# A change to a kernel

A Trainium2 kernel in raw Bass. Each change is traced through the code before it is run; then its result is given, and at the end why.

## The inputs

From the reference program:

~~~python
D_MODEL = 1024
BATCH = 1
SEQ = 512
DEPTH = 2
DEC_BATCH = 8
DEC_SEQ = 1
PAST_LEN = 1024
PAGE_SIZE = 128
HEAD_DIM = 64
H_RET = 8
H_SB = 8
RET_WIDTH = H_RET * HEAD_DIM
SB_WIDTH = H_SB * HEAD_DIM
IN0_WIDTH = 4 * RET_WIDTH + 4 * SB_WIDTH
RET_CHUNK = 128
ROPE_BASE = 10000.0
Q_BLOCK = 128
H_NSA = 16
G_NSA = 2
HPG = H_NSA // G_NSA
NSA_WIDTH = H_NSA * HEAD_DIM
KV_WIDTH = G_NSA * HEAD_DIM
IN1_SIZES = (NSA_WIDTH, KV_WIDTH, KV_WIDTH, KV_WIDTH, KV_WIDTH, KV_WIDTH, KV_WIDTH, NSA_WIDTH, 3 * H_NSA)
IN1_WIDTH = NSA_WIDTH * 2 + KV_WIDTH * 6 + 3 * H_NSA
CMP_BLOCK = 32
SEL_BLOCK = 64
TOP_N = 16
WINDOW = 512
FORCE_BONUS = 1000.0
NEG_INF = -1e30
EPS = 1e-6
kernel_name = 'hybrid_retention_stickbreak_nsa_step'
~~~

The reference program's inputs, by name, type and shape:

~~~text
x_prompt: float32 [1, 512, 1024]
x_sample: float32 [8, 1, 1024]
state_ret: float32 [8, 8, 64, 64]
cache_sb_k: float32 [80, 128, 8, 64]
cache_sb_v: float32 [80, 128, 8, 64]
cache_cmp_k: float32 [80, 128, 2, 64]
cache_cmp_v: float32 [80, 128, 2, 64]
cache_sel_k: float32 [80, 128, 2, 64]
cache_sel_v: float32 [80, 128, 2, 64]
cache_win_k: float32 [8, 512, 2, 64]
cache_win_v: float32 [8, 512, 2, 64]
page_table: int32 [8, 8]
norm0_g: float32 [1024]
w_in0: float32 [1024, 4096]
ret_gn_g: float32 [8, 64]
sb_qn_g: float32 [64]
sb_kn_g: float32 [64]
w_out0: float32 [1024, 1024]
norm1_g: float32 [1024]
w_in1: float32 [1024, 2864]
nsa_qn_g: float32 [64]
cmp_kn_g: float32 [64]
sel_kn_g: float32 [64]
win_kn_g: float32 [64]
cmp_pe: float32 [32, 64]
w_cmp_k: float32 [32, 64, 64]
w_cmp_v: float32 [32, 64, 64]
w_out1: float32 [1024, 1024]
~~~

## The kernel

This version passes the check below. Parts that the changes do not touch are left out, as marked.

~~~python
import math
from contextlib import ExitStack, contextmanager
import numpy as np
import concourse.bass as bass
from concourse import mybir
F32 = mybir.dt.float32
I32 = mybir.dt.int32
ALU = mybir.AluOpType
ACT = mybir.ActivationFunctionType
AX = mybir.AxisListType
P = 128
D = 1024
KT = D // P
SEQ = 512
NT = SEQ // P
NB = 8
PAST = 1024
PAGE = 128
NPG = PAST // PAGE
DH = 64
H = 8
HW = H * DH
NHP = H // 2
CH = 512
W0 = 8 * HW
W1 = 2864
HN = 16
G = 2
HPG = HN // G
CB = 32
NCB = PAST // CB
NPB = SEQ // CB
NSB = PAST // 64
EPS = 1e-6
NEG = -1e30
SCALE = DH ** -0.5
SQ, SK, SV, SG, RQ, RK, RV, RG = range(8)
SECTION = [(i + 4) % 8 for i in range(8)]
AUX = [("ident", P), ("tri_neg", P), ("ones_neg", P), ("strict", P), ("strict_neg", P),
# ... lines 40 to 46 left out
AT = {}
# ... lines 48 to 51 left out
NAUX = _n
def constants():
    f = np.float32
    c = np.zeros((P, NAUX), f)
    def put(name, a):
        a = np.asarray(a, f)
        lo, hi = AT[name]
        c[:a.shape[0], lo:hi] = a.reshape(a.shape[0], -1)
    i = np.arange(P)
    row, col = i[:, None], i[None, :]
# ... lines 62 to 75 left out
    put("gamma", np.exp(lg[head]))
    half = DH // 2
    inv = (10000.0 ** (-np.arange(half, dtype=f) / half)).astype(f)
    pos = np.concatenate([np.arange(SEQ), np.full(P, PAST)]).reshape(NT + 1, P).T.astype(f)
    ang = pos[:, :, None] * inv
    put("cosine", np.concatenate([np.cos(ang), np.cos(ang)], -1))
    put("sine", np.concatenate([-np.sin(ang), np.sin(ang)], -1))
    put("half_ones", (row // DH == np.arange(2)[None, :]))
    put("mean_ones", (row // DH == col // DH) / DH)
    put("own_head", (np.arange(H)[:, None] == np.arange(HW)[None, :] // DH))
    put("to_row", np.broadcast_to(np.eye(NB)[None], (NB, NB, NB)))
    put("own_group", ((i[:, None] % HN) // HPG == np.arange(G)[None, :]))
    bg = np.arange(NB * G)
    put("group_sum", ((i[:, None] // HPG) == bg[None, :]))
    put("spread", (bg[:, None] == i[None, :] // HPG))
    put("cmp_own", np.where(i[:, None] // HN == np.arange(NB * NCB)[None, :] // NCB, 0, NEG))
    blk = np.arange(NSB)
    put("forced", np.broadcast_to(1000.0 * ((blk == 0) | (blk == NSB - 1)), (NB * G, NSB)))
    put("block_no", np.broadcast_to(blk + 1.0, (NB * G, NSB)))
    t = np.arange(SEQ).reshape(NT, P).T[:, :, None]
# ... lines 96 to 100 left out
    def __init__(self, eng, sem):
        self.eng, self.sem, self.n, self.base = eng, sem, 0, 0
    def done(self, ins):
        ins.then_inc(self.sem, 1)
        self.n += 1
        self.eng.wait_ge(self.sem, self.base + self.n)
    @contextmanager
    def loop(self, count, steps):
        start = self.n
        with self.eng.Fori(0, count) as i:
            self.base, self.n = i * steps + start, 0
            yield i
            assert self.n == steps, (self.n, steps)
        self.base, self.n = 0, start + count * steps
class Marks:
    def __init__(self, sem, names):
        self.sem, self.names, self.given = sem, names, 0
    def next(self, name):
        assert self.names[self.given] == name, name
        self.given += 1
        return self.sem, 1
    def at(self, name):
        return self.sem, self.names.index(name) + 1
def build(nc, ins, outs):
    with ExitStack() as ctx:
        def sb(name, shape, dt=F32):
            return ctx.enter_context(nc.sbuf_tensor(name, shape, dt))
        def sem(name):
            return ctx.enter_context(nc.semaphore(name))
        def dram(name, shape):
            return nc.dram_tensor(name, shape, F32, kind="Internal").ap()
        ps = ctx.enter_context(nc.psum_tensor("ps", [P, 8, CH], F32))
        z = sb("z", [P, NT + 1, W0])
        wring = sb("wring", [P, 2, KT, CH])
        xres = sb("xres", [P, NT + 1, D])
        aux = sb("consts", [P, NAUX])
        NX, NQ, NPAGES = KT * (SEQ + NB), NB * HW, 4 * HW
        arena = sb("arena", [P, NX + NQ + NPAGES])
        xnT = arena[:, 0:NX].rearrange("p (k n) -> p k n", k=KT)
        qbc = arena[:, NX:NX + NQ].rearrange("p (b c) -> p b c", b=NB)
        pages = arena[:, NX + NQ:].rearrange("p (s c) -> p s c", s=4)
        work = sb("work", [P, 3072])
        S_ret = sb("S_ret", [P, NHP, DH])
        a_st = sb("a_st", [P, HW // NB])
        kqT = sb("kqT", [P, 2 * NHP * NB])
        stats = sb("stats", [P, 96])
        table = sb("table", [1, NB * NPG], I32)
        def cst(name, rows=P):
            lo, hi = AT[name]
            return aux[0:rows, lo:hi]
        def flat(a):
            return a.rearrange("p a b -> p (a b)")
        xflat = flat(xres[:])
# ... lines 154 to 158 left out
        page_loaded = [sem(f"page_loaded{i}") for i in range(4)]
        page_free = sem("page_free")
# ... lines 161 to 169 left out
        sb_staged, sb_turned, sb_T, sb_z, sb_ln, sb_sp, sb_la, sb_masked, sb_a, sb_o, sb_mixed = (
            sem("sb_" + x) for x in ("staged", "turned", "T", "z", "ln", "sp", "la", "masked", "a", "o", "mixed"))
        ds_scores, ds_ln, ds_sp, ds_la, ds_lasum, ds_a, ds_stage, ds_o, ds_om, ds_row, ds_mixed = (
            sem("ds_" + x) for x in ("scores", "ln", "sp", "la", "lasum", "a", "stage", "o", "om", "row", "mixed"))
# ... lines 174 to 183 left out
        P_OFF, PT_OFF = 2864, 3376
        N_CMP = NB * NCB + NPB
# ... lines 186 to 194 left out
        KZ = 2 * SEQ + NPB
# ... lines 196 to 230 left out
        sv_used, sv_sent, sv_row = sem("sv_used"), sem("sv_sent"), sem("sv_row")
        def sec(t, s, r=None):
            return z[0:(r or rows[t]), t, s * HW:(s + 1) * HW]
        def quarters(a, e):
            return [(c // P * 32, c, min(c + P, e)) for c in range(a, e, P)]
        def heads(a):
            return a.rearrange("p (h d) -> p h d", d=DH)
        def bc(a, shape):
            return a.broadcast_to(shape)
        def page_group(eng, name, col, dst, sem_):
            src = ins[name].rearrange("n p g d -> n p (g d)")
            for m in range(4):
                page = eng.value_load(table[0:1, bass.ds(col + m, 1)], min_val=0, max_val=src.shape[0] - 1)
                eng.dma_start(dst[:, m * P:(m + 1) * P].rearrange("p (a c) -> p a c", a=1),
                              src[bass.ds(page, 1)].rearrange("n p c -> p n c")).then_inc(sem_, 16)
        qk_st = xflat[:, 256:256 + 1024]
        qBD = xflat[:, 1280:2304].rearrange("p (a b n) -> p a b n", a=NHP, b=2)
        kT_r = xflat[:, 2304:2816]
        attm = xflat[:, 2816:3840]
        kd = xflat[:, 3840:4352]
        o_tmp = xflat[:, 4352:4864]
        tmp = work[:, 0:512]
        tmp2 = work[:, 512:1024]
        zs = work[:, 1024:1536]
        spz = work[:, 1536:2048]
        tail = work[:, 2048:2560]
        lnz = work[:, 2560:3072]
        A_rs, B_rs = arena[:, NX:NX + 2048], arena[:, NX + 2048:NX + NQ]
        def by_pair(a):
            return a.rearrange("p (b a e) -> p b a e", b=NB, a=NHP)
        with nc.Block() as block:
            @block.sync
            def _(sp):
                sp.dma_start(aux[:], ins["aux"]).then_inc(s_aux, 16)
                x_tiles = ins["x_prompt"].rearrange("b (t p) d -> p (b t) d", p=P)
                x_rows = ins["x_sample"].rearrange("b s d -> (b s) d")
                sp.dma_start(xres[:, 0:NT, :], x_tiles).then_inc(s_x, 16)
# ... lines 268 to 274 left out
                with sp.Fori(0, 2) as i:
                    for u in range(2):
                        sp.wait_ge(mm_done, 10 * i + 5 * (3 + u))
                        sp.dma_start(wring[:, u], w_in0[:, :, bass.ds(i * 2 * CH + u * CH, CH)]).then_inc(w_loaded[u], 16)
                sp.wait_ge(bank_free, 5 + 5 * 7)
                sp.dma_start(d_rv, sec(NT, RV)).then_inc(rv_sent, 16)
                sp.wait_ge(rv_sent, 16)
                sp.wait_ge(ds_scores, 1)
                for u in range(2):
                    half = slice(u * DH, (u + 1) * DH)
                    sp.dma_start(by_pair(A_rs)[half], ins["state_ret"].rearrange("b (a u) d e -> u d b a e", u=2)[u]).then_inc(rs_in, 16)
                    for b in range(NB):
                        row = d_rv.rearrange("b (a u e) -> b u a e", u=2, e=DH)[b, u]
                        sp.dma_start(by_pair(B_rs)[half, b], row.partition_broadcast(DH)).then_inc(rs_in, 16)
                w_out0 = ins["w_out0"].rearrange("(k p) n -> p k n", p=P)
                for u in range(2):
# ... lines 291 to 293 left out
                def store(out, src):
                    sp.dma_start(out, src).then_inc(stored, 16)
                    n_store[0] += 16
# ... lines 297 to 303 left out
                    store(outs["o2"].rearrange("b (a u) d e -> u d (b a) e", u=2)[u], S_ret[u * DH:(u + 1) * DH])
                sp.wait_ge(rs_S, 1)
                for u in range(2):
                    store(outs["o3"].rearrange("b (a u) d e -> u d b a e", u=2)[u], by_pair(A_rs)[u * DH:(u + 1) * DH])
                sp.wait_ge(rs_row, 1)
                sp.dma_start(d_ro.rearrange("u b a e -> u (b a e)"), B_rs[0:2]).then_inc(rs_sent, 16)
                sp.wait_ge(rs_sent, 16)
                for u in range(2):
                    sp.dma_start(B_rs[0:NB, 0:HW].rearrange("b (a u e) -> b a u e", u=2, e=DH)[:, :, u], d_ro[u]).then_inc(rs_back, 16)
                sp.wait_ge(ds_row, 1)
                sp.dma_start(xres[:, 0:NT, :], x_tiles).then_inc(xr_loaded, 16)
                sp.dma_start(xres[0:NB, NT, :], x_rows).then_inc(xr_loaded, 16)
                w_in1 = ins["w_in1"].rearrange("(k p) n -> p k n", p=P)
                for c in range(NC1):
                    n, w = 10 + c, min(CH, W1 - c * CH)
                    sp.wait_ge(mm_done, 5 * (n - 1))
                    sp.dma_start(wring[:, n % 2, :, 0:w], w_in1[:, :, c * CH:c * CH + w]).then_inc(w_loaded[n % 2], 16)
                for k, name in ((18, "cache_win_k"), (19, "cache_win_v")):
                    store(outs[f"o{k}"].rearrange("b s g d -> b (s g d)")[:, 0:511 * G * DH],
# ... lines 323 to 360 left out
            def _(pool):
# ... lines 362 to 365 left out
                def load_pages(cache, before):
                    src = ins[cache].rearrange("n p h d -> n p (h d)")
                    with pool.Fori(0, NB * NPG // 4) as r:
                        for u in range(4):
                            pool.wait_ge(page_free, r * 4 + (before + u + 1))
                            page = pool.value_load(table[0:1, bass.ds(r * 4 + u, 1)], min_val=0, max_val=src.shape[0] - 1)
                            pool.dma_start(pages[:, u:u + 1, :], src[bass.ds(page, 1)].rearrange("n p c -> p n c")
                                           ).then_inc(page_loaded[u], 16)
                load_pages("cache_sb_k", 0)
                with pool.Fori(0, NT) as t:
# ... lines 376 to 387 left out
                for win, loaded, used in (("cache_win_k", sk_loaded, sk_turned), ("cache_win_v", sv_loaded, sv_used)):
                    with pool.Fori(0, NB) as b:
                        pool.wait_ge(used, b * 3 + 3)
                        pool.dma_start(slot1[:, 2].rearrange("p (t c) -> p t c", t=4),
                                       ins[win][bass.ds(b, 1)].rearrange("b (t p) g d -> p (b t) (g d)", p=P)).then_inc(loaded[2], 16)
            kT_s = xflat[:, 1024:1536]
            def q_s(h2):
                return xflat[:, 1536 + h2 * 512:2048 + h2 * 512]
            def sp_s(h2, s):
                off = 2560 + h2 * 1280 + [0, 512, 896, 1152][s]
                return xflat[:, off:off + (NT - s) * P]
            def a_s(h2, s):
                off = RQ * HW + h2 * HW
                return z[:, s, off:off + (NT - s) * P]
            def xk(w):
                return arena[:, 4672 + w * 512:5184 + w * 512]
# ... lines 404 to 406 left out
            def nmax(u):
                return small[:, 16 + u % 8:17 + u % 8]
            def dens(u):
                t, h2, br = units[u]
                c = 32 + 6 * (t % 2) + 2 + 2 * br + h2
                return small[:, c:c + 1]
            units = [(t, h2, br) for t in range(NT) for h2 in range(2) for br in range(2)]
            blocks = [(h2, s) for h2 in range(2) for s in (3, 2, 1, 0)]
            NBK = len(blocks)
            @block.tensor
            def _(pe):
                ident = cst("ident")
                def turn(source, done_sem, ready_sem, free_sem, before):
                    for t in range(NT + 1):
                        n, r = before + t, rows[t]
                        pe.wait_ge(ready_sem, n + 1) if ready_sem is not None else None
                        if t >= 2:
                            pe.wait_ge(free_sem, n - 1)
                        for k in range(KT):
                            b = 4 + 2 * (t % 2) + k // 4
                            mm = pe.transpose(ps[:, b, (k % 4) * P:(k % 4) * P + r], source(t, k), ident[0:r, 0:r])
                        mm.then_inc(done_sem, 1)
# ... lines 429 to 489 left out
                with pe.Fori(0, NHP) as i:
# ... lines 491 to 496 left out
                    def scores(j):
                        h2, s = blocks[j]
                        pe.wait_ge(sb_sp, i * NBK + (j + 1))
                        pe.matmul(ps[:, 2 + j % 2, 0:(NT - s) * P], kT_s[:, s * P:(s + 1) * P], q_s(h2)[:, s * P:SEQ],
                                  start=True, stop=True).then_inc(sb_z, 1)
                    def values(h2):
                        pe.wait_ge(sb_a, i * NBK + (4 * h2 + 6))
                        pe.wait_ge(sb_mixed, i * 2 + (h2 + 1))
                        for t in range(NT):
                            for s in range(t + 1):
                                mm = pe.matmul(ps[:, 6 + h2, t * DH:(t + 1) * DH], a_s(h2, s)[:, (t - s) * P:(t - s + 1) * P],
                                               z[:, s, bass.ds(i * P + (SV * HW + h2 * DH), DH)], start=(s == 0), stop=(s == t))
                        mm.then_inc(sb_o, 1)
                    scores(0)
                    scores(1)
                    for j, (h2, s) in enumerate(blocks):
                        N = (NT - s) * P
                        bank = 4 + j % 2
                        pe.wait_ge(sb_sp, i * NBK + (j + 3))
                        pe.wait_ge(sb_a, i * NBK + (j + 1))
                        pe.matmul(ps[:, bank, 0:N], cst("tri_neg"), sp_s(h2, s), start=True, stop=False)
                        for j2 in range(s + 1, NT):
                            pe.matmul(ps[:, bank, (j2 - s) * P:N], cst("ones_neg"), sp_s(h2, j2), start=False, stop=False)
                        pe.matmul(ps[:, bank, 0:N], kT_s[:, s * P:(s + 1) * P], q_s(h2)[:, s * P:SEQ],
                                  start=False, stop=True).then_inc(sb_la, 1)
                        if j + 2 < NBK:
                            scores(j + 2)
                        if j == 4:
                            values(0)
                    values(1)
                with pe.Fori(0, NB) as b:
                    pe.wait_ge(ds_stage, b + 1)
                    pe.wait_ge(ds_om, b + 1)
                    for j in range(NPG):
                        pe.wait_ge(page_loaded[j % 4], b * 32 + 16 * (NB * NPG // 4 + j // 4 + 1))
                        pe.matmul(ps[0:H, 0, :], a_st[:, j * H:(j + 1) * H], pages[:, j % 4, :],
                                  start=(j == 0), stop=(j == NPG - 1)).then_inc(page_free, 1)
                pe.wait_ge(ds_om, NB + 1)
                for b in range(NB):
                    mm = pe.matmul(ps[0:NB, 1, :], cst("to_row", NB)[:, b * NB:(b + 1) * NB], xflat[0:NB, b * HW:(b + 1) * HW],
                                   start=(b == 0), stop=(b == NB - 1))
                mm.then_inc(ds_row, 1)
                pe.wait_ge(ds_mixed, 1)
                pe.wait_ge(rs_done, 1)
                pe.wait_ge(sb_mixed, H + 2)
                turn(lambda t, k: z[0:rows[t], t, ((RG if k < 4 else SG) * HW + (k % 4) * P):((RG if k < 4 else SG) * HW + (k % 4 + 1) * P)],
                     mix_turned, None, mix_T, 0)
                pe.wait_ge(mix_T, 5)
                for u in range(2):
# ... lines 546 to 600 left out
                with pe.Fori(0, HN // 2) as i:
# ... lines 602 to 612 left out
                    def s1(u):
                        t, h2, br = units[u]
                        N = (t + 1) * P
                        pe.wait_ge(n_p, i * 16 + (u + 1))
                        pe.matmul(ps[:, u % 4, 0:N], qTs[:, t * P:(t + 1) * P], Kz[:, bass.ds(g, 1), h2, br * SEQ:br * SEQ + N],
                                  start=True, stop=True).then_inc(n_s, 1)
                    def turn_p(u):
                        t, h2, br = units[u]
                        pe.wait_ge(n_p, i * 16 + (u + 5))
                        pe.wait_ge(n_pt[br], i * 8 + (u // 2 + 1))
                        for s in range(t + 1):
                            mm = pe.transpose(ps[:, 4 + br, s * P:(s + 1) * P], z[:, u % 4, P_OFF + s * P:P_OFF + (s + 1) * P], ident)
                        mm.then_inc(n_t, 1)
# ... lines 626 to 677 left out
                    def turn_k(q):
                        pe.wait_ge(sk_loaded[q], (b * 64 + 64) if q < 2 else (b * 16 + 16))
                        pe.wait_ge(sk_T, b * 3 + (q + 1))
                        for m in range(4):
                            mm = pe.transpose(ps[:, 4 + q, m * P:(m + 1) * P], slot1[:, q, m * P:(m + 1) * P], ident)
                        mm.then_inc(sk_turned, 1)
# ... lines 684 to 716 left out
            def _(act):
                st = Steps(act, act_step)
                def rsqrt(a, n, sem_, value):
                    st.done(nc.scalar.activation(a, a, ACT.Ln, bias=EPS, scale=1.0 / n))
                    nc.scalar.activation(a, a, ACT.Exp, scale=-0.5).then_inc(sem_, 1)
                    act.wait_ge(sem_, value)
                def norm_x(layer):
                    for t in range(NT + 1):
                        r = rows[t]
                        st.done(nc.scalar.activation(work[0:r, 2 * D:3 * D], xres[0:r, t, :], ACT.Square,
                                                     accum_out=stats[0:r, 80 + t:81 + t]))
                    rsqrt(stats[:, 80:85], D, rstd_x, layer + 1)
                    for t in range(NT + 1):
                        r, n = rows[t], 5 * layer + t
                        if t >= 2:
                            act.wait_ge(xt_summed, n - 1)
                        nc.scalar.activation(work[0:r, (t % 2) * D:(t % 2 + 1) * D], xres[0:r, t, :], ACT.Copy,
                                             scale=stats[0:r, 80 + t:81 + t]).then_inc(xn_ready, 1)
                LOG_EXP = "natural_log_exp_and_others"
# ... lines 736 to 740 left out
                for n in range(NCHUNK0):
# ... lines 742 to 750 left out
                    if n in (SQ, SK):
                        act.wait_ge(ssq_ready, n + 1)
                        rsqrt(stats[:, 0:40], DH, rstd_ready, n + 1)
                        if n == SQ:
                            act.wait_ge(sections_ready, 1)
                            act.dma_start(d_sq, sec(NT, SQ)).then_inc(sq_sent, 16)
                            act.wait_ge(sq_sent, 16)
                            act.dma_start(arena[:, NX:NX + NQ], d_sq.rearrange("(o b) c -> o (b c)", o=1)[0].partition_broadcast(P)).then_inc(sq_spread, 16)
                def softplus_tail(src, dst, sem_):
                    st.done(nc.scalar.activation(dst, src, ACT.Abs))
                    st.done(nc.scalar.activation(dst, dst, ACT.Exp, scale=-1.0))
                    nc.scalar.activation(dst, dst, ACT.Ln, bias=1.0).then_inc(sem_, 1)
# ... lines 763 to 767 left out
                with st.loop(NT, 1) as t:
                    nc.scalar.activation(qk_st.rearrange("p (a c) -> p a c", a=1), z[:, bass.ds(t, 1), RQ * HW:(RK + 1) * HW],
                                         ACT.Copy).then_inc(ret_staged, 1)
                    act.wait_ge(ret_turned, t + 1)
                    for u in range(2):
                        half = slice(u * DH, (u + 1) * DH)
                        nc.scalar.activation(qBD[half, :, u, :], ps[half, 0, :].rearrange("p (a n) -> p a n", a=NHP), ACT.Copy).then_inc(ret_T, 1)
                    nc.scalar.activation(kT_r, ps[:, 1, :], ACT.Copy).then_inc(ret_T, 1)
                    act.wait_ge(gn_sum, t + 1)
                    st.done(nc.scalar.activation(stats[:, 40:48], stats[:, 40:48], ACT.Ln, bias=EPS, scale=1.0 / DH))
                    nc.scalar.activation(stats[:, 40:48], stats[:, 40:48], ACT.Exp, scale=-0.5).then_inc(gn_rstd, 1)
                    act.wait_ge(ret_o, t + 1)
                    act.wait_ge(ret_kd, t + 1)
                act.wait_ge(rs_sum, 1)
                nc.scalar.activation(B_rs[0:2].rearrange("p (a c) -> p a c", a=4), ps[0:2, 0:4, :], ACT.Copy).then_inc(rs_row, 1)
                act.wait_ge(ds_lasum, 1)
                nc.scalar.activation(zs, zs, ACT.Exp).then_inc(ds_a, 1)
                act.wait_ge(zeroed, 2)
                act.sem_inc(sb_a, 2)
                with st.loop(NHP, 2 * NBK) as i:
                    nc.scalar.activation(xflat[:, 0:1024].rearrange("p (t w c) -> p t w c", t=NT, w=2),
                                         z[:, 0:NT, 0:2 * HW].rearrange("p t (w c) -> p t w c", w=2)[:, :, :, bass.ds(i * P, P)],
                                         ACT.Copy).then_inc(sb_staged, 1)
                    act.wait_ge(sb_turned, i + 1)
                    for u in range(2):
                        half = slice(u * DH, (u + 1) * DH)
                        nc.scalar.activation(q_s(u)[half], ps[half, 0, :], ACT.Copy, scale=SCALE).then_inc(sb_T, 1)
                    nc.scalar.activation(kT_s, ps[:, 1, :], ACT.Copy).then_inc(sb_T, 1)
                    def tail_of(j):
                        h2, s = blocks[j]
                        act.wait_ge(sb_z, i * NBK + (j + 1))
                        act.wait_ge(sb_sp, i * NBK + (j + 1))
                        softplus_tail(ps[:, 2 + j % 2, 0:(NT - s) * P], (tmp, tmp2)[j % 2][:, 0:(NT - s) * P], sb_ln)
                    tail_of(0)
                    for j, (h2, s) in enumerate(blocks):
                        if j + 1 < NBK:
                            tail_of(j + 1)
                        act.wait_ge(sb_masked, i * NBK + (j + 1))
                        act.wait_ge(sb_mixed, i * 2 + (h2 + 1))
                        nc.scalar.activation(a_s(h2, s), ps[:, 4 + j % 2, 0:(NT - s) * P], ACT.Exp).then_inc(sb_a, 1)
                act.wait_ge(ds_a, 1)
                with act.Fori(0, NB) as b:
                    nc.scalar.activation(a_st[:], zs[:, bass.ds(b * NB * H, NB * H)], ACT.Copy).then_inc(ds_stage, 1)
                    act.wait_ge(page_free, b * NPG + (4 + NB * NPG + NPG))
                act.wait_ge(gn_sum, NT + 1)
                rsqrt(stats[0:NB, 40:48], DH, gn_rstd, NT + 1)
                act.wait_ge(w_loaded[0], 16 * 5)
                for t in range(NT + 1):
                    act.wait_ge(mix_turned, t + 1)
                    b, r = 4 + 2 * (t % 2), rows[t]
                    nc.scalar.activation(xnT[:, :, t * P:t * P + r],
                                         ps[:, b:b + 2, :].rearrange("p b (k n) -> p (b k) n", k=4)[:, :, 0:r], ACT.Copy).then_inc(mix_T, 1)
                nc.scalar.preload_act_table_set(LOG_EXP)
                act.wait_ge(bank_free, 5 + 50)
# ... lines 822 to 855 left out
                act.wait_ge(cm_proj, 2)
                nc.scalar.activation(cvT[:, 0:N_CMP], ps[:, 3, 0:N_CMP], ACT.Copy).then_inc(cvT_ready, 1)
                act.wait_ge(kz_turned, 1)
                for w in range(2):
                    nc.scalar.activation(xk(w), ps[:, w, :], ACT.Copy).then_inc(kz_T, 1)
                act.wait_ge(kz_ready, 1)
                act.sem_inc(n_p, 4)
                act.sem_inc(n_pt[1], 1)
                with st.loop(HN // 2, 0) as i:
                    nc.scalar.activation(q_tok.rearrange("p (t c) -> p t c", t=NT), z[:, 0:NT, bass.ds(i * P, P)], ACT.Copy).then_inc(nq_staged, 1)
                    act.wait_ge(nq_turned, i + 1)
                    nc.scalar.activation(qTs, ps[:, 4, :], ACT.Copy, scale=SCALE).then_inc(nq_T, 1)
                    act.wait_ge(nc_max, i + 1)
                    nc.scalar.activation(p_cmp[:, :, :, 0:NPB], p_cmp[:, :, :, 0:NPB], ACT.Exp).then_inc(nc_exp, 1)
                    act.wait_ge(nc_turned, i + 1)
                    nc.scalar.activation(p_cmpT, ps[:, 4, :], ACT.Copy).then_inc(nc_T, 1)
                    def exp(u):
                        t, h2, br = units[u]
                        N = (t + 1) * P
                        act.wait_ge(n_max, i * 16 + (u + 1))
                        act.wait_ge(n_t, i * 16 + (u + 1))
                        if u % 4 == 0:
                            act.wait_ge(n_o, i * 4 + (t + 1))
                        nc.scalar.activation(z[:, u % 4, P_OFF:P_OFF + N], ps[:, u % 4, 0:N], ACT.Exp, bias=nmax(u),
                                             accum_out=dens(u)).then_inc(n_p, 1)
                    exp(0)
                    for u in range(16):
# ... lines 883 to 885 left out
                        if br == 1:
                            act.wait_ge(n_t, i * 16 + (u + 5))
                            act.wait_ge(n_av, i * 16 + (u + 1))
                            N = (t + 1) * P
                            nc.scalar.activation(z[:, u % 4, PT_OFF:PT_OFF + N], ps[:, 5, 0:N], ACT.Copy).then_inc(n_pt[1], 1)
                act.wait_ge(*marks_pe.at("r_turned"))
                nc.scalar.activation(QT, ps[:, 1, 0:P], ACT.Copy).then_inc(*marks_act.next("r_QT"))
                act.wait_ge(*marks_dve.at("i_max"))
                nc.scalar.activation(p_imp, p_imp, ACT.Exp, bias=stats[:, 4:5], accum_out=stats[:, 5:6]).then_inc(*marks_act.next("i_exp"))
                act.wait_ge(*marks_pe.at("i_sum"))
                nc.scalar.activation(arena[:, 4864:5120], ps[:, 3, 0:2 * P], ACT.Copy).then_inc(*marks_act.next("i_T"))
                act.wait_ge(*marks_dve.at("r_pad"))
                with act.Fori(0, NB) as b:
                    act.wait_ge(sk_turned, b * 3 + 2)
                    page_group(act, "cache_sel_k", b * NPG + 4, slot1[:, 1], sk_loaded[1])
                    act.wait_ge(sk_scored, b * 3 + 3)
                    nc.scalar.activation(q_st, Qpad[:, bass.ds(b * P, P)], ACT.Copy).then_inc(sk_q, 1)
                act.wait_ge(*marks_dve.at("sk_max"))
                sel, win = ps[:, 0:2, :].rearrange("p a c -> p (a c)"), ps[:, 2, :]
# ... lines 905 to 918 left out
            def _(dve):
                st = Steps(dve, dve_step)
                TT, TS, STT, RED = (nc.vector.tensor_tensor, nc.vector.tensor_scalar,
# ... lines 922 to 925 left out
                def turned_x(layer):
                    gain = cst(f"gain_in{layer}")
                    for t in range(NT + 1):
                        r, n = rows[t], 5 * layer + t
                        dve.wait_ge(xt_summed, n + 1)
                        b = 4 + 2 * (t % 2)
                        TT(xnT[:, :, t * P:t * P + r], ps[:, b:b + 2, :].rearrange("p b (k n) -> p (b k) n", k=4)[:, :, 0:r],
                           bc(gain.unsqueeze(2), [P, KT, r]), ALU.mult).then_inc(xnT_ready, 1)
# ... lines 934 to 963 left out
                with st.loop(NB * NPG // 4, 4) as r:
                    for u in range(4):
                        dve.wait_ge(page_loaded[u], r * 16 + 16)
                        TT(tmp.rearrange("p (a c) -> p a c", a=1), pages[:, u:u + 1, :], qbc[:, bass.ds(r // 2, 1), :], ALU.mult).then_inc(page_free, 1)
                        dve.wait_ge(page_free, r * 4 + (4 + u + 1))
                        st.done(RED(zs[:, bass.ds(r * 4 * H + u * H, H)], heads(tmp), AX.X, ALU.add))
                TS(zs, zs, SCALE, None, ALU.mult).then_inc(ds_scores, 1)
                dve.wait_ge(ds_scores, 1)
                def rotate(n, value):
# ... lines 973 to 994 left out
                for j in reversed(range(NPG - 1)):
# ... lines 996 to 998 left out
                    else:
                        add.then_inc(ds_sp, 1)
                def group_norm(o, r, gate, n, sem_, wait=None):
                    mean, var = stats[0:r, 48:56], stats[0:r, 40:48]
                    st.done(RED(mean, heads(o), AX.X, ALU.add))
                    st.done(TS(mean, mean, 1.0 / DH, None, ALU.mult))
                    st.done(TT(heads(o), heads(o), bc(mean.unsqueeze(2), [r, H, DH]), ALU.subtract))
                    st.done(TT(tmp[0:r], o, o, ALU.mult))
                    RED(var, heads(tmp[0:r]), AX.X, ALU.add).then_inc(gn_sum, 1)
                    dve.wait_ge(gn_rstd, n)
                    st.done(TT(heads(o), heads(o), bc(var.unsqueeze(2), [r, H, DH]), ALU.mult))
                    st.done(TT(o, o, cst("gain_ret", r), ALU.mult))
                    TT(gate, gate, o.rearrange("p (a c) -> p a c", a=1), ALU.mult).then_inc(sem_, 1)
                dve.wait_ge(bank_free, 5 + 5 * NCHUNK0)
                with st.loop(NT, 9) as t:
# ... lines 1014 to 1028 left out
                kq = kqT[:].rearrange("p (w a b) -> p w b a", w=2, b=NB)
                dve.wait_ge(rs_in, 16 * 18)
                st.done(TT(by_pair(B_rs), by_pair(B_rs), bc(kq[:, 1].unsqueeze(3), [P, NB, NHP, DH]), ALU.mult))
                st.done(TT(by_pair(A_rs), by_pair(A_rs), bc(cst("gamma").unsqueeze(1).unsqueeze(3), [P, NB, NHP, DH]), ALU.mult))
                STT(A_rs, B_rs, SCALE, A_rs, ALU.mult, ALU.add).then_inc(rs_S, 1)
                dve.wait_ge(rs_S, 1)
                TT(by_pair(B_rs), by_pair(A_rs), bc(kq[:, 0].unsqueeze(3), [P, NB, NHP, DH]), ALU.mult).then_inc(rs_t, 1)
                dve.wait_ge(ds_la, 1)
                TT(zs, zs, ps[:, 7, :], ALU.add).then_inc(ds_lasum, 1)
                st.done(nc.vector.memset(q_s(0)[DH:P], 0.0))
                nc.vector.memset(q_s(1)[0:DH], 0.0).then_inc(zeroed, 1)
                dve.sem_inc(sb_sp, 2)
                dve.sem_inc(sb_mixed, 2)
                with st.loop(NHP, NBK) as i:
                    def softplus(j):
                        h2, s = blocks[j]
                        N = (NT - s) * P
                        dve.wait_ge(sb_ln, i * NBK + (j + 1))
                        st.done(STT(sp_s(h2, s), ps[:, 2 + j % 2, 0:N], 0.0, (tmp, tmp2)[j % 2][:, 0:N], ALU.max, ALU.add))
                        TT(sp_s(h2, s)[:, 0:P], sp_s(h2, s)[:, 0:P], cst("strict"), ALU.mult).then_inc(sb_sp, 1)
                    def mix(h2):
                        dve.wait_ge(sb_o, i * 2 + (h2 + 1))
                        gate = z[:, 0:NT, bass.ds(i * P + (SG * HW + h2 * DH), DH)]
                        TT(gate, gate, ps[:, 6 + h2, 0:NT * DH].rearrange("p (t d) -> p t d", d=DH), ALU.mult).then_inc(sb_mixed, 1)
                    softplus(0)
                    for j, (h2, s) in enumerate(blocks):
                        if j + 1 < NBK:
                            softplus(j + 1)
                        dve.wait_ge(sb_la, i * NBK + (j + 1))
                        TT(ps[:, 4 + j % 2, 0:P], ps[:, 4 + j % 2, 0:P], cst("strict_neg"), ALU.add).then_inc(sb_masked, 1)
                        if j == 5:
                            mix(0)
                    mix(1)
                dve.sem_inc(ds_om, 1)
                with dve.Fori(0, NB) as b:
                    dve.wait_ge(page_free, b * NPG + (4 + NB * NPG + NPG))
                    TT(xflat[0:NB, bass.ds(b * HW, HW)], ps[0:H, 0, :], cst("own_head", H), ALU.mult).then_inc(ds_om, 1)
                dve.wait_ge(rs_back, 32)
                group_norm(B_rs[0:NB, 0:HW], NB, sec(NT, RG).rearrange("p (a c) -> p a c", a=1), NT + 1, rs_done)
                dve.wait_ge(ds_row, 1)
                TT(sec(NT, SG), sec(NT, SG), ps[0:NB, 1, :], ALU.mult).then_inc(ds_mixed, 1)
                def add_residual(n, u):
                    for t in range(NT + 1):
                        dve.wait_ge(mm_done, 5 * n + t + 1)
                        for row, a, e in (quarters(0, CH) if t == NT else [(0, 0, CH)]):
                            x = xres[0:rows[t], t, u * CH + a:u * CH + e]
                            add = TT(x, x, ps[row:row + rows[t], t, 0:e - a], ALU.add)
                        add.then_inc(bank_free, 1)
# ... lines 1077 to 1080 left out
                def squares(a, t, col, n):
                    r = rows[t]
                    x = z[0:r, t, a:a + n * DH]
                    st.done(TT(tmp3[0:r, 0:n * DH], x, x, ALU.mult))
                    return RED(stats[0:r, col:col + n], heads(tmp3[0:r, 0:n * DH]), AX.X, ALU.add)
                def scaled(a, t, col, n, gain):
                    r = rows[t]
                    x = heads(z[0:r, t, a:a + n * DH])
                    st.done(TT(x, x, bc(stats[0:r, col:col + n].unsqueeze(2), [r, n, DH]), ALU.mult))
                    return TT(x, x, bc(cst(gain, r).unsqueeze(1), [r, n, DH]), ALU.mult)
# ... lines 1091 to 1165 left out
                with st.loop(HN // 2, 5 + 16 + 4 * 4) as i:
# ... lines 1167 to 1178 left out
                    def row_max(u):
                        t, h2, br = units[u]
                        N = (t + 1) * P
                        dve.wait_ge(n_s, i * 16 + (u + 1))
                        st.done(TT(ps[:, u % 4, t * P:N], ps[:, u % 4, t * P:N], cst("causal_neg"), ALU.add))
                        RED(nmax(u), ps[:, u % 4, 0:N], AX.X, ALU.max, negate=True).then_inc(n_max, 1)
                    def combine(t):
                        dve.wait_ge(n_av, i * 16 + (4 * t + 8))
                        d, c = small[:, 32 + 6 * (t % 2):38 + 6 * (t % 2)], small[:, 48:54]
                        gates = z[:, t, bass.ds(i * 6 + BG, 6)].rearrange("p (u x) -> p x u", x=3)
                        st.done(nc.vector.reciprocal(c, d))
                        st.done(TT(c.rearrange("p (x u) -> p x u", u=2), c.rearrange("p (x u) -> p x u", u=2), gates, ALU.mult))
                        TT(o3.rearrange("p (x d) -> p x d", x=6), ps[:, 6 + t % 2, 0:3 * P].rearrange("p (x d) -> p x d", x=6),
                           bc(c.unsqueeze(2), [P, 6, DH]), ALU.mult).then_inc(n_o, 1)
                        dve.wait_ge(n_o, i * 4 + (t + 3))
                        st.done(RED(o3b, o3.rearrange("p (x c) -> p c x", x=3), AX.X, ALU.add))
                        gate = z[:, t:t + 1, bass.ds(i * P + GATE, P)]
                        st.done(TT(gate, gate, o3b.rearrange("p (a c) -> p a c", a=1), ALU.mult))
                    row_max(0)
                    for u in range(16):
# ... lines 1199 to 1201 left out
                        if br == 0:
                            dve.wait_ge(n_t, i * 16 + (u + 5))
                            dve.wait_ge(n_av, i * 16 + (u + 1))
                            N = (t + 1) * P
# ... lines 1206 to 1282 left out
SHAPES = {
# ... lines 1284 to 1287 left out
DIRECT = ["x_prompt", "x_sample", "state_ret", "cache_sb_k", "cache_sb_v", "cache_cmp_k", "cache_cmp_v",
          "cache_sel_k", "cache_sel_v", "cache_win_k", "cache_win_v", "page_table", "w_in0", "w_out0",
          "w_in1", "w_cmp_k", "w_cmp_v", "w_out1"]
KV = (1, SEQ, G, DH)
KVS = (NB, 1, G, DH)
WB = (NB, 512, G, DH)
OUTS = [(1, SEQ, D), (NB, 1, D), (1, H, DH, DH), (NB, H, DH, DH), (1, SEQ, H, DH), (1, SEQ, H, DH),
        (NB, 1, H, DH), (NB, 1, H, DH), KV, KV, KV, KV, KV, KV, KVS, KVS, KVS, KVS, WB, WB]
def parameters(aux, inputs):
    def put(name, a):
        lo, hi = AT[name]
        aux[:, lo:hi] = a
# ... lines 1300 to 1308 left out
def kernel(**inputs):
    import concourse.bacc as bacc
    from concourse.bass_utils import run_bass_kernel_spmd
    inputs = {k: np.asarray(v) for k, v in inputs.items()}
    arrays = {name: np.ascontiguousarray(inputs[name]) for name in DIRECT}
    arrays["aux"] = parameters(constants(), inputs)
    nc = bacc.Bacc("TRN2", target_bir_lowering=False, num_devices=1)
    ins = {k: nc.dram_tensor(k, a.shape, mybir.dt.from_np(a.dtype), kind="ExternalInput").ap() for k, a in arrays.items()}
    outs = {f"o{i}": nc.dram_tensor(f"o{i}", s, F32, kind="ExternalOutput").ap() for i, s in enumerate(OUTS)}
    build(nc, ins, outs)
    r = run_bass_kernel_spmd(nc, [arrays], core_ids=[0])
    return tuple(r.results[0][f"o{i}"] for i in range(len(OUTS)))
~~~

## The check

Each version is built for the chip and then run in the instruction-level simulator with its race detector on. The run must end, and the outputs must be finite and agree with the reference within bounds. A version can fail by a data race, a semaphore race, a deadlock, NaN or inf, wrong values, a read of memory that it has not written, or a refusal by the build. The simulator fills memory that was never written with NaN and refuses most reads of bytes that still belong to an earlier tile. The race detector takes semaphore waits and drains, with what follows from them, as order. Queue order serves between TensorE's matmuls and transposes, except in the row-tile case below; on another engine it does not order a compute instruction's write after an earlier compute instruction's read, whatever the distance. It also counts as data races, when nothing orders them, two engines on one PSUM bank and 32-partition quadrant, reads included; two matmuls from different row tiles of one tiling mode into one bank and quadrant; and two Pool instructions in which different Q7 cores both read or both write the same 16 partitions, the cores being counted from each operand's start partition. A wait on an engine's compute instruction covers its earlier compute instructions. Most reads of SBUF or PSUM bytes last written under another tensor's name are refused, padding included.

## Change 1, to the kernel above

~~~diff
--- before.py
+++ after.py
@@ -82,8 +82,8 @@
     put("sine", np.concatenate([-np.sin(ang), np.sin(ang)], -1))
     put("half_ones", (row // DH == np.arange(2)[None, :]))
     put("mean_ones", (row // DH == col // DH) / DH)
-    put("own_head", (np.arange(H)[:, None] == np.arange(HW)[None, :] // DH))
-    put("to_row", np.broadcast_to(np.eye(NB)[None], (NB, NB, NB)))
+    put("own_head", (i[:, None] % 32 == np.arange(HW)[None, :] // DH))
+    put("to_row", np.broadcast_to(np.eye(NB)[None], (P, NB, NB)))
     put("own_group", ((i[:, None] % HN) // HPG == np.arange(G)[None, :]))
     bg = np.arange(NB * G)
     put("group_sum", ((i[:, None] // HPG) == bg[None, :]))
@@ -141,7 +141,6 @@
         pages = arena[:, NX + NQ:].rearrange("p (s c) -> p s c", s=4)
         work = sb("work", [P, 3072])
         S_ret = sb("S_ret", [P, NHP, DH])
-        a_st = sb("a_st", [P, HW // NB])
         kqT = sb("kqT", [P, 2 * NHP * NB])
         stats = sb("stats", [P, 96])
         table = sb("table", [1, NB * NPG], I32)
@@ -255,6 +254,8 @@
         spz = work[:, 1536:2048]
         tail = work[:, 2048:2560]
         lnz = work[:, 2560:3072]
+        a_st = work[:, 1536:2048].rearrange("p (j c) -> p j c", c=32)
+        om = arena[:, 0:NB * HW]
         A_rs, B_rs = arena[:, NX:NX + 2048], arena[:, NX + 2048:NX + NQ]
         def by_pair(a):
             return a.rearrange("p (b a e) -> p b a e", b=NB, a=NHP)
@@ -310,7 +311,7 @@
                 sp.wait_ge(rs_sent, 16)
                 for u in range(2):
                     sp.dma_start(B_rs[0:NB, 0:HW].rearrange("b (a u e) -> b a u e", u=2, e=DH)[:, :, u], d_ro[u]).then_inc(rs_back, 16)
-                sp.wait_ge(ds_row, 1)
+                sp.wait_ge(sb_mixed, H + 2)
                 sp.dma_start(xres[:, 0:NT, :], x_tiles).then_inc(xr_loaded, 16)
                 sp.dma_start(xres[0:NB, NT, :], x_rows).then_inc(xr_loaded, 16)
                 w_in1 = ins["w_in1"].rearrange("(k p) n -> p k n", p=P)
@@ -504,9 +505,17 @@
                         pe.wait_ge(sb_mixed, i * 2 + (h2 + 1))
                         for t in range(NT):
                             for s in range(t + 1):
-                                mm = pe.matmul(ps[:, 6 + h2, t * DH:(t + 1) * DH], a_s(h2, s)[:, (t - s) * P:(t - s + 1) * P],
+                                mm = pe.matmul(ps[:, 6, (NT * h2 + t) * DH:(NT * h2 + t + 1) * DH], a_s(h2, s)[:, (t - s) * P:(t - s + 1) * P],
                                                z[:, s, bass.ds(i * P + (SV * HW + h2 * DH), DH)], start=(s == 0), stop=(s == t))
                         mm.then_inc(sb_o, 1)
+                    def sample_page(j):
+                        if j % NPG == 0:
+                            pe.wait_ge(ds_stage, i + 1)
+                            pe.wait_ge(ds_om, i * 2 + (j // NPG + 1))
+                        pe.wait_ge(page_loaded[j % 4], i * 64 + 16 * (NB * NPG // 4 + j // 4 + 1))
+                        row = j % 4 * 32
+                        pe.matmul(ps[row:row + 32, 7, :], a_st[:, j, :], pages[:, j % 4, :],
+                                  start=(j % NPG < 4), stop=(j % NPG >= 4)).then_inc(page_free, 1)
                     scores(0)
                     scores(1)
                     for j, (h2, s) in enumerate(blocks):
@@ -523,17 +532,12 @@
                             scores(j + 2)
                         if j == 4:
                             values(0)
+                        sample_page(2 * j)
+                        sample_page(2 * j + 1)
                     values(1)
-                with pe.Fori(0, NB) as b:
-                    pe.wait_ge(ds_stage, b + 1)
-                    pe.wait_ge(ds_om, b + 1)
-                    for j in range(NPG):
-                        pe.wait_ge(page_loaded[j % 4], b * 32 + 16 * (NB * NPG // 4 + j // 4 + 1))
-                        pe.matmul(ps[0:H, 0, :], a_st[:, j * H:(j + 1) * H], pages[:, j % 4, :],
-                                  start=(j == 0), stop=(j == NPG - 1)).then_inc(page_free, 1)
                 pe.wait_ge(ds_om, NB + 1)
                 for b in range(NB):
-                    mm = pe.matmul(ps[0:NB, 1, :], cst("to_row", NB)[:, b * NB:(b + 1) * NB], xflat[0:NB, b * HW:(b + 1) * HW],
+                    mm = pe.matmul(ps[0:NB, 1, :], cst("to_row")[:, b * NB:(b + 1) * NB], om[:, b * HW:(b + 1) * HW],
                                    start=(b == 0), stop=(b == NB - 1))
                 mm.then_inc(ds_row, 1)
                 pe.wait_ge(ds_mixed, 1)
@@ -782,9 +786,13 @@
                 nc.scalar.activation(B_rs[0:2].rearrange("p (a c) -> p a c", a=4), ps[0:2, 0:4, :], ACT.Copy).then_inc(rs_row, 1)
                 act.wait_ge(ds_lasum, 1)
                 nc.scalar.activation(zs, zs, ACT.Exp).then_inc(ds_a, 1)
+                act.wait_ge(ds_a, 1)
                 act.wait_ge(zeroed, 2)
                 act.sem_inc(sb_a, 2)
                 with st.loop(NHP, 2 * NBK) as i:
+                    act.wait_ge(page_free, i * 2 * NPG + (4 + NB * NPG))
+                    nc.scalar.activation(a_st[:, :, 0:H], zs[:, bass.ds(i * 2 * NPG * H, 2 * NPG * H)].rearrange("p (j h) -> p j h", h=H),
+                                         ACT.Copy).then_inc(ds_stage, 1)
                     nc.scalar.activation(xflat[:, 0:1024].rearrange("p (t w c) -> p t w c", t=NT, w=2),
                                          z[:, 0:NT, 0:2 * HW].rearrange("p t (w c) -> p t w c", w=2)[:, :, :, bass.ds(i * P, P)],
                                          ACT.Copy).then_inc(sb_staged, 1)
@@ -805,10 +813,6 @@
                         act.wait_ge(sb_masked, i * NBK + (j + 1))
                         act.wait_ge(sb_mixed, i * 2 + (h2 + 1))
                         nc.scalar.activation(a_s(h2, s), ps[:, 4 + j % 2, 0:(NT - s) * P], ACT.Exp).then_inc(sb_a, 1)
-                act.wait_ge(ds_a, 1)
-                with act.Fori(0, NB) as b:
-                    nc.scalar.activation(a_st[:], zs[:, bass.ds(b * NB * H, NB * H)], ACT.Copy).then_inc(ds_stage, 1)
-                    act.wait_ge(page_free, b * NPG + (4 + NB * NPG + NPG))
                 act.wait_ge(gn_sum, NT + 1)
                 rsqrt(stats[0:NB, 40:48], DH, gn_rstd, NT + 1)
                 act.wait_ge(w_loaded[0], 16 * 5)
@@ -1035,10 +1039,12 @@
                 TT(by_pair(B_rs), by_pair(A_rs), bc(kq[:, 0].unsqueeze(3), [P, NB, NHP, DH]), ALU.mult).then_inc(rs_t, 1)
                 dve.wait_ge(ds_la, 1)
                 TT(zs, zs, ps[:, 7, :], ALU.add).then_inc(ds_lasum, 1)
+                st.done(nc.vector.memset(a_st, 0.0))
                 st.done(nc.vector.memset(q_s(0)[DH:P], 0.0))
                 nc.vector.memset(q_s(1)[0:DH], 0.0).then_inc(zeroed, 1)
                 dve.sem_inc(sb_sp, 2)
                 dve.sem_inc(sb_mixed, 2)
+                dve.sem_inc(ds_om, 1)
                 with st.loop(NHP, NBK) as i:
                     def softplus(j):
                         h2, s = blocks[j]
@@ -1049,20 +1055,22 @@
                     def mix(h2):
                         dve.wait_ge(sb_o, i * 2 + (h2 + 1))
                         gate = z[:, 0:NT, bass.ds(i * P + (SG * HW + h2 * DH), DH)]
-                        TT(gate, gate, ps[:, 6 + h2, 0:NT * DH].rearrange("p (t d) -> p t d", d=DH), ALU.mult).then_inc(sb_mixed, 1)
+                        TT(gate, gate, ps[:, 6, h2 * NT * DH:(h2 + 1) * NT * DH].rearrange("p (t d) -> p t d", d=DH), ALU.mult).then_inc(sb_mixed, 1)
+                    def own_columns(b2):
+                        dve.wait_ge(page_free, i * 2 * NPG + (4 + NB * NPG + NPG * (b2 + 1)))
+                        TT(om[:, bass.ds(i * 2 * HW + b2 * HW, HW)], ps[:, 7, :], cst("own_head"), ALU.mult).then_inc(ds_om, 1)
                     softplus(0)
                     for j, (h2, s) in enumerate(blocks):
                         if j + 1 < NBK:
                             softplus(j + 1)
+                        if j == 4:
+                            own_columns(0)
                         dve.wait_ge(sb_la, i * NBK + (j + 1))
                         TT(ps[:, 4 + j % 2, 0:P], ps[:, 4 + j % 2, 0:P], cst("strict_neg"), ALU.add).then_inc(sb_masked, 1)
                         if j == 5:
                             mix(0)
                     mix(1)
-                dve.sem_inc(ds_om, 1)
-                with dve.Fori(0, NB) as b:
-                    dve.wait_ge(page_free, b * NPG + (4 + NB * NPG + NPG))
-                    TT(xflat[0:NB, bass.ds(b * HW, HW)], ps[0:H, 0, :], cst("own_head", H), ALU.mult).then_inc(ds_om, 1)
+                    own_columns(1)
                 dve.wait_ge(rs_back, 32)
                 group_norm(B_rs[0:NB, 0:HW], NB, sec(NT, RG).rearrange("p (a c) -> p a c", a=1), NT + 1, rs_done)
                 dve.wait_ge(ds_row, 1)
~~~

### Trace

1. The diff, hunk by hunk.
- `constants`: `own_head` becomes `i % 32 == col // 64` on 128 rows; `to_row` grows from 8 to 128 rows.
- Tensor `a_st` removed; the name becomes `work[:, 1536:2048]` as 16 blocks of 32 columns. New `om = arena[:, 0:4096]`.
- SP: the `xres` reload waits `sb_mixed` 10 in place of `ds_row` 1.
- PE: `values` uses bank 6 for both heads. New `sample_page(j)` in the loop, bank 7, rows `j % 4 * 32`. The tail loop over `NB` is removed. The `to_row` matmuls read `om`.
- ACT: new wait `ds_a`; staging moves into the loop behind `page_free`; the old staging loop goes.
- DVE: memset of `a_st`, early `sem_inc(ds_om, 1)`, `mix` reads bank 6, `own_columns` reads bank 7 and writes `om`; the old loop goes.

2. Constants and arithmetic. Does the four-quadrant sum equal the old one? Pages j and j+4 accumulate in quadrant `j % 4`, with head h on row 32q+h. `own_head` keeps columns 64h to 64h+63 on row 32q+h and gives zero on rows 32q+8 to 32q+31. Block b of `to_row` has column b equal to one on all 128 rows, so the product puts the sum over partitions on row b and zero elsewhere. Accumulated over b, bank 1 rows 0 to 7 hold the eight samples. `put` writes `a.shape[0]` rows and the widths 512 and 64 are unchanged. Closed.

3. `a_st` over `spz`. Can the memset overwrite `spz` while it is still read? The memset comes after `dve.wait_ge(ds_la, 1)`, a PE increment for the product read from bank 7 on the next line. The DVE adds over `spz` and `tail` release PE through `ds_sp`, so they precede it too; part of those lines is left out. In the loop `tmp` and `tmp2` end at column 1024 and `zs` ends at 1536, so nothing printed there touches 1536:2048. The memset ends with `st.done`, before the `q_s(1)` memset that increments `zeroed`; ACT waits `zeroed` 2 before it writes `a_st[:, :, 0:H]`. Columns 8 to 31 stay zero, so rows 8 to 31 of a quadrant are finite zeros.

4. ACT staging. `zs` is written by the `Exp` on the same engine, and the added `act.wait_ge(ds_a, 1)` orders it. The slice is `i*128` to `i*128+127`: sixteen pages by eight heads, samples 2i and 2i+1. For i=0, 0:128; for i=3, 384:512, the end of `zs`. The wait before it is 68, 84, 100, 116. `page_free` is 4 plus 64 key pages = 68, then one per value matmul, so 84 means all sixteen matmuls that read the previous `a_st` have completed. No write after read is open.

5. Page ring. Pool waits `r*4 + before + u + 1`. The value-page call is left out; the count needed is `before` = 64. Value page g then waits 65+g, which is 68 plus g-3 matmuls, so matmul g-4 on that slot is done. PE waits `i*64 + 16*(16 + j//4 + 1)`. For i=0, j=0 that is 272, the 17th load of slot 0. For i=1, j=5 it is 64+288=352, the 22nd load of slot 1: global page 21 is the sixth value load of slot 1, and 16+6=22. For i=3, j=15 it is 192+336=528... check: 16*(16+3+1)=320.

6. Correction of the last figure: 192+320=512, the 32nd load of slot 3, and 16 key plus 16 value loads are 32. The count agrees.

7. `ds_om` and bank 7. The early increment gives 1; `own_columns(0)` of pass i brings 2i+2 and `own_columns(1)` brings 2i+3. Page 0 waits 2i+1, page 8 waits 2i+2. `own_columns(0)` waits `page_free` 76+16i, `own_columns(1)` 84+16i. So PE and DVE alternate on bank 7: pages 0-7, read, pages 8-15, read. For i=3 the last value is 9, which `pe.wait_ge(ds_om, NB + 1)` asks for. Is DVE's read of bank 7 before the loop, `TT(zs, zs, ps[:, 7, :])`, safe from page 0? Page 0 also waits `ds_stage` 1, which ACT gives only after `zeroed`, and `zeroed` is carried by a later DVE instruction. Closed by `ds_stage`.

8. Matmul form. lhsT is [128, 32], rhs [128, 512], output 32 partitions at 0/32/64/96 and one 2 KiB bank. All contract over 128 rows, so no two row tiles differ. `start` for `j % 8 < 4` clears written-bits; the Trainium skill's PSUM page gives the zero region as the bank times the quadrants written. Starting quadrant 1 therefore leaves quadrant 0's bits, and pages 4 to 7 add. All 128 rows are written before DVE reads them.

9. Bank 6 shared by both heads. Can `values(1)` write while `mix(0)` reads? Its wait `sb_mixed` is 2i+2: for i=0 that is 2, met by the early `sem_inc(sb_mixed, 2)`, so this wait does not cover `mix(0)`. It also waits `sb_a` 8i+10: two initial plus all eight exps. Exp 7 waits `sb_masked` 8i+8, and DVE issues that `TT` at j=7, after `mix(0)` at j=5. A wait on an engine's compute instruction covers its earlier compute instructions, so `mix(0)` is finished. Next pass: `values(0)` waits `sb_a` 8(i+1)+6, hence exps 0 to 3 and masks 0 to 3 of that pass, which follow `mix(1)`. Ordered. Columns 0:256 and 256:512 are disjoint and each t group closes before the next `start`, so cleared bits lose no sum; `mix` reads the matching columns.

10. Can the interleaving deadlock? Pass i, j=4. DVE runs `softplus(5)`, which needs ACT's tail 5, which needs `scores(5)`, issued by PE at j=3 before pages 6 and 7. DVE then waits for pages 0 to 7, all issued by the end of PE's j=3. PE at j=4 needs `sb_sp` 8i+7 (softplus 0-4) and exps 0-2, then for `values(0)` exp 3, which needs mask 3: past already. Page 8 then needs `own_columns(0)`, which stands before DVE's wait on `sb_la` of j=4. No cycle.
At j=7 PE needs softplus 0-7, issued by DVE at j=6, and exps 0-5. Pages 14 and 15 follow, then `values(1)`, `mix(1)`, `own_columns(1)`. ACT's next staging needs page 15, which needs nothing from the next pass. In the first pass, the 68 comes from DVE's key loop. Closed.

11. `om` over `xnT`. `NX` = 8*520 = 4160, so `om` ends at 4096, below `A_rs`. The old `xnT` readers are the input projections; DVE has waited `bank_free` 5+5*`NCHUNK0`, the draining of their results. All of `om` is written under `arena` before PE reads it. ACT's next write to `xnT` waits `mix_turned`, on PE instructions behind the `to_row` matmuls. Closed.

12. The SP wait. The reload overwrites `xflat` up to column 4096 on all rows and up to 5120 on rows 0 to 7, including `sp_s` there. `sb_mixed` 10 is two plus eight mixes, so it is `mix(1)` of i=3; it waited `sb_o` 8, the last `values(1)`, after every PE read of `kT_s`, `q_s` and `sp_s`. ACT's staging and DVE's `softplus` are earlier in the same chain. `om` no longer lies there, so `ds_row` is not needed.

13. Removed waits. ACT's final `page_free` wait goes; its next work waits `gn_sum` 5, given by DVE after the last `own_columns(1)`. PE's bank 1 write follows its wait on `ds_om` 9. `turn` enters banks 6 and 7 after `sb_mixed` 10 and `ds_om` 9. Step counts: `own_columns` uses no `st.done`, so DVE stays at 8 and ACT at 16 per pass; the memset's step is outside the loop.

14. Weighing. No race, cycle or wrong index was met. The riskiest new access is `values(1)` into bank 6 beside `mix(0)`, since its own `sb_mixed` wait is too low; `pe.wait_ge(sb_a, i * NBK + (4 * h2 + 6))` closes it through `sb_masked`. Remaining doubt lies in left-out Pool and arena lines. The forecast is a pass.

Verdict before the run: it passes the check (chance of passing: 88 in 100).

### Result

The version passed the check.

## Why change 1 passed

A near version deadlocked:

~~~text
DeadlockException: Deadlock detected!
simulate(): machine quiescent with 6 timeline(s) still parked — deadlock:
  Core 0: DVE waits for PE, PE waits for DVE.
  The program has branches, so an instruction said to be still to come may never run.
  Core 0: DVE is stuck at I-4463 (TensorTensor, kernel.py:1067): sb_la (Sem141) is 5 and must be >= 6. PE I-1193 (Matmult, kernel.py:529) adds 1 on each pass of its loop, and PE is stuck in that loop at I-1305; 7 more instructions would add to it.
[cut]
~~~

From that version to this one:

~~~diff
--- before.py
+++ after.py
@@ -1064,9 +1064,10 @@
                         if j + 1 < NBK:
                             softplus(j + 1)
+                        if j == 4:
+                            own_columns(0)
                         dve.wait_ge(sb_la, i * NBK + (j + 1))
                         TT(ps[:, 4 + j % 2, 0:P], ps[:, 4 + j % 2, 0:P], cst("strict_neg"), ALU.add).then_inc(sb_masked, 1)
                         if j == 5:
                             mix(0)
-                            own_columns(0)
                     mix(1)
                     own_columns(1)
~~~

The easiest place to break is the handshake on bank 7. In each pass PE runs pages 0 to 7, then page 8 (the first of its j == 4 trip) waits `pe.wait_ge(ds_om, i * 2 + (j // NPG + 1))`, that is 2i+2. Only `own_columns(0)` gives that value.

This version calls it under `if j == 4:`, before DVE's `dve.wait_ge(sb_la, i * NBK + (j + 1))`. Its own wait, `page_free` 76+16i, needs pages 0 to 7, all issued by the end of PE's j == 3 trip. The preceding `softplus(5)` needs `scores(5)`, also issued in that trip. So the call can finish while PE stands at page 8.

The near version put the call after `mix(0)` under `if j == 5:`. DVE then had to pass the j == 5 wait on `sb_la` first. In pass 0 that wait is for 6, but the sixth increment is PE's in its j == 5 trip, behind page 8, which waits for `ds_om` 2. The message reports `sb_la` at 5 where 6 is needed, and DVE and PE waiting on each other. That PE's blocked wait is page 8's is likely: it follows from the code, as the printed message does not name it.

The deciding rule comes from the code: each engine runs its stream in order, so the signal must stand ahead of any wait that depends on PE passing page 8.

On a chip. No chip run of this version is shown, and a pass in the simulator leaves that open.

The trace in hindsight. The forecast was right. Step 10 decided it: "Page 8 then needs `own_columns(0)`, which stands before DVE's wait on `sb_la` of j=4". Step 9 rightly closed bank 6 through `sb_a` and `sb_masked`. One false figure: step 5 has "192+336=528"; the value is 192+320=512, as step 6 says. Steps 3, 5 and 11 rested partly on left-out lines: the `spz` adds and the other `zeroed` increment, the value-page call with `before` 64, and the other users of the arena. The pass settles these doubts for the simulator only.

To carry over. When a second handshake is interleaved into a loop that already has one between the same two engines, place each signal on the page: it must come before the first wait whose increment its partner issues only after receiving that signal.
